# A change to a kernel

A Trainium2 kernel in Tile. Each change is traced through the code before it is run; then its result is given, and at the end why.

## The inputs

From the reference program:

~~~python
D_MODEL = 1024
BATCH = 1
SEQ = 256
DEPTH = 2
GRID_W = 64
CTX_LEN = 256
EPS = 1e-6
POOL_WINDOWS = (2, 4, 8, 16)
POOL_GROUPS = 4
POOL_GROUP_DIM = D_MODEL // 16
POOL_WIDTH = POOL_GROUPS * POOL_GROUP_DIM
SGU_CHUNK = 128
SGU_HEADS = 4
SGU_HEAD_DIM = D_MODEL // 16
SGU_WIDTH = SGU_HEADS * SGU_HEAD_DIM
NA_HEAD_DIM = 64
NA_HEADS = D_MODEL // 128
NA_WIDTH = NA_HEADS * NA_HEAD_DIM
NA_KH = 8
NA_KW = 16
ROPE_THETA = 10000.0
N_BRANCH = 3
D_FF = 4 * D_MODEL
P_END = POOL_WIDTH
U_END = P_END + SGU_WIDTH
VS_END = U_END + SGU_WIDTH
Q_END = VS_END + NA_WIDTH
K_END = Q_END + NA_WIDTH
V_END = K_END + NA_WIDTH
PROJ_COLS = V_END + N_BRANCH * D_MODEL
SPLIT_POINTS = (P_END, U_END, VS_END, Q_END, K_END, V_END)
N_MIXERS = 3
D_FF_2 = 4 * D_MODEL
NORM_EPS = 1e-6
ROPE_BASE = 10000.0
A_HEADS = 8
A_DQK = D_MODEL // (2 * A_HEADS)
A_DV = D_MODEL // A_HEADS
A_CHUNK = 128
A_IN = 2 * A_HEADS * A_DQK + A_HEADS * A_DV + D_MODEL + 4 * A_HEADS
SWA_HEADS = 16
def setup_inputs(seed=0):
    out = dict(first_inputs(seed))
    for name, value in second_inputs(seed + 1).items():
        if name != "x":
            out[name + "_2"] = value
    return out
def setup_inputs(seed=0):
    import zlib
    import numpy as np
    out = dict(_drawn_inputs(seed))
    spreads = {}
    factors = {'na_rpb': 7.042,
     'norm_mix_2': 6.592,
     'norm_ffn_2': 4.599,
     'mlstm_head_norm_2': 8.0,
     'swa_sink_2': 8.0,
     'final_norm_2': 2.797}
    for name, (base, spread) in spreads.items():
        noise = np.random.default_rng([zlib.crc32(name.encode()), seed]).standard_normal(out[name].shape)
        drawn = base * np.exp(spread * noise) if base else spread * noise
        out[name] = jnp.asarray(drawn.astype(out[name].dtype))
    for name, factor in factors.items():
        out[name] = (out[name] * factor).astype(out[name].dtype)
    return out
~~~

## The kernel

This version passes the check below. Parts that the changes do not touch are left out, as marked.

~~~python
import numpy as np
import ml_dtypes
import concourse.bacc as bacc
import concourse.bass as bass
import concourse.tile as tile
from concourse import mybir
from concourse.bass_utils import run_bass_kernel_spmd
F32 = mybir.dt.float32
F32R = mybir.dt.float32r
BF16 = mybir.dt.bfloat16
AF = mybir.ActivationFunctionType
ALU = mybir.AluOpType
AX = mybir.AxisListType
P = 128
D = 1024
KT = 8
T = 512
L = 256
EPS = 1e-6
NEG = -1e30
PAD = 8
LP = L + 2 * PAD
CTX, LAT = 0, 1
class Builder:
# ... lines 25 to 31 stand in the diff
        self.xp = pool("xp", bufs=1)
        self.wp = pool("wp", bufs=1)
        self.pp = pool("pp", bufs=1, space=bass.MemoryType.PSUM)
# ... lines 35 to 51 stand in the diff
    def stt(self, out, a, scalar, b, op0, op1):
        return self.nc.vector.scalar_tensor_tensor(out, a, scalar, b, op0, op1)
    def mm(self, out, lhsT, rhs, start=True, stop=True, **kw):
        return self.nc.tensor.matmul(out, lhsT=lhsT, rhs=rhs, start=start, stop=stop, **kw)
    def tr(self, out, in_):
        k = in_.shape[0]
        return self.nc.tensor.transpose(out, in_, self.ident[:k, :k])
    def split(self, src, hi, lo):
        self.act(hi, src)
        self.nc.vector.tensor_sub(lo, src, hi.bitcast(F32))
    def wload(self, ap, kt):
        n = kt * P
        raw = self.wp.tile([P, n], F32, tag="raw", bufs=2, name=self.name("raw"))
        self.nc.sync.dma_start(raw, ap)
        hi = self.wp.tile([P, n], F32R, tag="whi", bufs=3, name=self.name("whi"))
# ... lines 67 to 69 left out
    def mm3(self, out, w, ks, xs, c0, c1):
        hi, lo = w
        last = len(ks) - 1
        for i, k in enumerate(ks):
            xh, xl = xs[i]
# ... lines 75 to 78 left out
    def group(self, tiles, ks_of, xs, cols, evac, mid=None):
        for a, e in cols:
            pss = [self.ps("mm")[:, :e - a] for _ in tiles]
            n = len(xs)
            for i in range(n):
                for ps, (d, w) in zip(pss, tiles):
                    k = ks_of(d)[i]
                    wh, wl = (x[:, k * P:(k + 1) * P] for x in w)
                    xh, xl = (x[:, a:e] for x in xs[i])
# ... lines 88 to 92 left out
            if mid:
                mid()
                mid = None
    def gemm(self, aps, xs, c0, evac, head=0, tail=0, order=(LAT, CTX), mid=None):
        kt, n = len(xs), len(aps)
        by_stream = [(L, T)] if c0 else [(s * L, (s + 1) * L) for s in order]
        i = 0
        while i < n:
            m = head if i == 0 else tail if i == n - tail else 1
            m = max(m, 1)
            tiles = [(i + j, self.wload(aps[i + j], kt)) for j in range(m)]
            last = i + m == n
            self.group(tiles, lambda d: range(kt), xs, by_stream if m > 1 else [(c0, T)], evac,
                       mid if last else None)
            self.drip()
            i += m
    def gemm2(self, aps, xs, c0, evac, tail=0, mid=None):
        n = len(aps)
        for i in range(n - tail):
            w = self.wload(aps[i], 8)
            for j in range(2):
                self.group([(2 * i + j, w)], lambda d: range(4 * (d % 2), 4 * (d % 2) + 4),
                           xs, [(c0, T)], evac)
            self.drip()
        if tail:
            ws = [self.wload(aps[i], 8) for i in range(n - tail, n)]
            for a, e in [(L, T)] if c0 else [(L, T), (0, L)]:
                for i, w in enumerate(ws):
                    for j in range(2):
                        d = 2 * (n - tail + i) + j
                        self.group([(d, w)], lambda d: range(4 * (d % 2), 4 * (d % 2) + 4),
                                   xs, [(a, e)], evac)
                if mid:
                    mid()
                    mid = None
    def load(self, pool, name, shape=None, dt=F32, tag=None):
        src = self.io[name]
# ... lines 130 to 132 left out
    def consts(self):
        nc, cp = self.nc, self.cp
        self.ident = self.load(cp, "ident")
# ... lines 136 to 147 left out
        for b in range(2):
# ... lines 149 to 152 left out
            ct = cp.tile([P, KT, 32], F32, name=f"ct{b}")
            nc.vector.memset(ct, 0.0)
            nc.vector.tensor_scalar_mul(ct[:, :, 0:2], th, 0.5)
            self.cT.append(ct)
        self.mod = [cp.tile([P, 6, KT, 2], F32, name=f"mod{i}") for i in range(4)]
    def mod_units(self, i, groups):
# ... lines 159 to 174 stand in the diff
                self.tr(pt[:, b, :], rows[:, b * P:(b + 1) * P])
            src = pt.rearrange("p b (g c) -> p g b c", g=4)[:, :, :, 0:2]
            bias = self.vec[i][:, 16 + cg * 8:16 + cg * 8 + 8]
            bias = bias.rearrange("p (g b) -> p g b", g=4).unsqueeze(3).to_broadcast([P, 4, 2, 2])
            dst = self.mod[i][:, cg].rearrange("p (g b) c -> p g b c", g=4)
            self.nc.vector.tensor_add(dst, src, bias)
        out = []
        for cg in groups:
            st = []
            out += [((i, cg), (lambda cg=cg, k=k, st=st: unit(cg, k, st))) for k in range(KT)]
        return out
    def drip(self, n=None):
# ... lines 187 to 197 stand in the diff
        sc = self.mod[i][:, 1 + 3 * which]
        a = self.cp.tile([P, KT, 2], F32, name=f"A{i}_{which}")
        g = self.vec[i][:, 8 * which:8 * which + 8].unsqueeze(2).to_broadcast([P, KT, 2])
        self.stt(a, sc, 1.0, g, ALU.add, ALU.mult)
        return a, self.mod[i][:, 3 * which]
    def rstd_rows(self, src):
# ... lines 204 to 210 stand in the diff
            else:
                nc.vector.tensor_add(acc, acc, sq)
        ps = self.ps("T", (P, 2))
        for j in range(2):
            self.mm(ps[:, j:j + 1], acc[:, j * P:(j + 1) * P], self.mean)
# ... lines 216 to 227 stand in the diff
        c0, c1 = s * L, (s + 1) * L
# ... lines 229 to 241 stand in the diff
                a, b = max(c0, s * L), min(c1, (s + 1) * L)
                if a < b:
# ... lines 244 to 250 stand in the diff
        hid = {}
        def up(q, head=0):
# ... lines 253 to 264 stand in the diff
            self.gemm([w1[4 * q + j] for j in range(4)], xs, c0, evac, head=head)
            hid[q] = hs
        def down(q, **kw):
            self.gemm2([w2[q, d] for d in range(4)], hid.pop(q), c0, self.add_to_h(g2), **kw)
        up(0, head=3)
        for q in range(1, 8):
            up(q)
            down(q - 1)
# ... lines 273 to 284 stand in the diff
        pt = self.ps("T", (P, 4, P))
        for j in range(n):
            self.tr(pt[:, j, :], src[:, c0 + j * P:c0 + (j + 1) * P])
        for j in range(n):
            self.act(dst(c0 // P + j), pt[:, j, :])
    def attend_lat(self, q, k, v, vcol, hb, bias, sink=None):
        nc = self.nc
        outs = []
        for qt in range(2):
            S = self.ps("S")
            self.mm(S, q[hb:hb + 64, L + qt * P:L + (qt + 1) * P], k[hb:hb + 64, :])
# ... lines 296 to 302 stand in the diff
                nc.vector.tensor_scalar_mul(mx[:, 2:3], mx[:, 1:2], -1.0)
            else:
# ... lines 305 to 321 stand in the diff
    def attend_ctx(self, q, k, hb):
        nc = self.nc
        S = self.ps("S", (P, 2, L))
        for qt in range(2):
            self.mm(S[:, qt, :], q[hb:hb + 64, qt * P:(qt + 1) * P], k[hb:hb + 64, :L])
# ... lines 327 to 351 stand in the diff
                for hh in range(2):
                    self.mm(o[64 * hh:64 * hh + 64, qt, :], v[b][:, vcols[hh]:vcols[hh] + 64],
                            pts[hh][qt][:, b, :], start=(b == 0), stop=(b == nb - 1))
        o = o.rearrange("p a b -> p (a b)")
        self.split(o, a[0][:, c0:c0 + L], a[1][:, c0:c0 + L])
def block1(b, ph, l, xs, after):
    nc, io = b.nc, b.io
    c0 = 0 if l == 0 else L
    segs = 2 if l == 0 else 1
    streams = (LAT, CTX)
    swT = b.load(ph, f"swT{l}", tag="swT")
    sgb = b.load(ph, f"sgb{l}", tag="sgb")
    wpl = b.load(ph, f"wpl{l}", tag="wpl")
    if l == 0:
        b.rope1 = b.load(ph, "rope1")
        b.perm1 = b.load(ph, "perm1")
# ... lines 368 to 402 stand in the diff
        for tt in range(2):
            for j in range(2):
                col = t2 * L + tt * P
                b.tr(pt[:, tt, j * P:(j + 1) * P], vs[j][:, col:col + P])
        for tt in range(2):
            st, mv, r = b.sm(6), b.sm(2), b.sm(2)
            nc.vector.bn_stats(st, pt[:, tt, :])
# ... lines 410 to 443 stand in the diff
        add(y[:, :, 2:270], x[:, :, 1:269], x[:, :, 3:271])
# ... lines 445 to 451 stand in the diff
            nc.gpsimd.tensor_mul(t[r0:r1, s0:], sr[r0:r1, :, PAD:PAD + L], ic)
        nc.gpsimd.tensor_sub(t[:, s0:], t[:, s0:], p[:, :, PAD:PAD + L])
        ps = b.ps("mm")[:, c0:]
        b.mm(ps, wpl[:, j, :], t.rearrange("p s t -> p (s t)")[:, c0:])
# ... lines 456 to 469 stand in the diff
        b.pair_out(pts, vt, (2 * j * 64, (2 * j + 1) * 64), a, L)
        if l == 0:
# ... lines 472 to 534 stand in the diff
            return
        b.act(kT[j - 1][:, a:e], ps, scale=0.125)
# ... lines 537 to 565 stand in the diff
        c = slice(j * P, (j + 1) * P)
        nc.vector.tensor_tensor_scan(M[:, c], b.ones[:64], e[:, c], m0[:, j:j + 1],
# ... lines 568 to 584 stand in the diff
    b.mm(pb, b.ones[:64], dg.rearrange("p a b -> p (a b)"))
    bc = ph.tile([P, 2, 4, 64], F32, name="bc")
    b.act(bc.rearrange("p a b c -> p (a b c)"), pb)
    dcol = ph.tile([P, 4, 2, 4], F32, name="dcol")
    for hh in range(2):
        r = slice(64 * hh, 64 * hh + 64)
        nc.vector.tensor_copy(
# ... lines 592 to 598 stand in the diff
        for c in range(4):
# ... lines 600 to 625 stand in the diff
            b.gemm([win[6 + j] for j in range(2)], xs, 0, evac_k)
        b.gemm([win[2 * hf + j] for j in range(2)], xs, 0,
               lambda j, ps, a, e: b.act(qT[j][:, a:e], ps))
        for c in range(4):
            nc.gpsimd.memset(v1[c][:, :, P:P + 1], 1.0)
# ... lines 631 to 641 stand in the diff
                        kw[:, 2 * p:2 * p + 2, :],
                        kt[p][:, c * P:(c + 1) * P].rearrange("p (h d) -> p h d", d=64),
                        cols[:, 1, c, r0:r0 + 2].unsqueeze(2).to_broadcast([P, 2, 64]))
                for p in range(2):
                    pc = b.ps("mm", (P, 129), s="kv")
                    for hh in range(2):
                        b.mm(pc[64 * hh:64 * hh + 64, :], kw[:, 2 * p + hh, :],
                             v1[c][:, 2 * p + hh, :])
                    if j == 0:
                        b.act(Cs[0][:, dr, p, :], pc)
                    else:
                        b.stt(Cs[j][:, dr, p, :], Cs[j - 1][:, dr, p, :],
# ... lines 654 to 660 stand in the diff
            S = b.ps("S", (P, 4, P))
            for c in range(4):
                cc = slice(c * P, (c + 1) * P)
                b.mm(S[:, c, :], kT[j][r, cc], qT[j][r, cc])
            for dr in range(2):
# ... lines 666 to 684 stand in the diff
                nc.vector.tensor_mul(W, W, S)
                for c2 in range(2):
                    pn = b.ps("mm", (P, 2, 129), s="num")
                    for cc in range(2):
                        c = 2 * c2 + cc
                        b.mm(pn[:, cc, :], W[:, c, :], v1[c][:, h4, :],
# ... lines 691 to 700 left out
                    for cc in range(2):
                        dst = hs[2 * c2 + cc][:, h4, :]
                        if dr == 0:
                            b.act(dst, pn[:, cc, :P], scale=dn[:, 4 + cc:5 + cc])
                        else:
                            b.stt(dst, pn[:, cc, :P], dn[:, 4 + cc:5 + cc], dst,
                                  ALU.mult, ALU.add)
# ... lines 708 to 721 stand in the diff
    prj = project(0)
    hs = [heads(0, prj[0], prj[1], prj[3], states(0, prj[2], prj[3]))]
# ... lines 724 to 746 stand in the diff
    rope2 = b.load(ph, "rope2")
    perm2 = b.load(ph, "perm2")
# ... lines 749 to 778 stand in the diff
                                    lambda qt: band[:, qt, :], sink[:, 2 * t + hh:2 * t + hh + 1]))
            vc.append((2 * (t // 4) + hh) * 64)
# ... lines 781 to 790 stand in the diff
        b = Builder(tc, io, stack)
        nc = tc.nc
# ... lines 793 to 811 stand in the diff
            b.rate = 0.0
            xs2 = []
# ... lines 814 to 820 stand in the diff
        A, S = xs2.pop()
        R = b.rstd_rows(lambda k: b.h[:, k, L:])
        for k in range(KT):
            hv = b.h[:, k, L:]
            b.stt(hv, hv, b.fin[:, k:k + 1], R, ALU.mult, ALU.mult)
        b.norm(xs2, LAT, A, S)
# ... lines 827 to 840 stand in the diff
    k, n = w.shape
    return w.reshape(k // P, P, n // P, P).transpose(2, 1, 0, 3).reshape(n // P, P, k)
def _pairs(w):
    t = _tiles(w.reshape(-1, 512, D)[0]) if w.shape[0] == 512 else None
    if t is None:
        return np.stack([_pairs(x) for x in w.reshape(-1, 512, D)])
# ... lines 847 to 851 left out
def _rope_tables(first):
    t = np.arange(L)
    r, c = (t // 64).astype(np.float32), (t % 64).astype(np.float32)
    inv = (np.float32(10000.0) ** (-np.arange(16, dtype=np.float32) / 16)).astype(np.float32)
    ang = np.concatenate([r[:, None] * inv, c[:, None] * inv], -1).astype(np.float32)
    cos, sin = np.cos(ang).T, np.sin(ang).T
# ... lines 858 to 864 stand in the diff
        if first:
            src, sg = (j + 1, -1.0) if j % 2 == 0 else (j - 1, 1.0)
        else:
            src, sg = (j + 32, -1.0) if j < 32 else (j - 32, 1.0)
        perm[h + src, i] = sg
    return tab, perm
def _rpb(rpb):
    t = np.arange(L)
    r, c = t // 64, t % 64
    st = np.clip(c - 8, 0, 48)
    ok = (c[None, :] >= st[:, None]) & (c[None, :] < st[:, None] + 16)
    dr = r[None, :] - r[:, None] + 7
    dc = np.clip(c[None, :] - c[:, None] + 15, 0, 30)
    return np.where(ok, rpb[:, dr, dc], np.float32(NEG)).reshape(8, 2, P, L)
def _layout(a):
# ... lines 880 to 893 left out
    for l in range(2):
# ... lines 895 to 907 left out
        wp = np.zeros((P, 2, P), np.float32)
# ... lines 909 to 925 left out
    w = a["mlstm_w_in_2"][0]
    wg = np.zeros((D, P), np.float32)
    for n, o in enumerate((0, 64, 32, 96)):
        wg[:, o:o + 8] = w[:, 3072 + 8 * n:3080 + 8 * n]
# ... lines 930 to 937 stand in the diff
    w = a["swa_w_in_2"][0]
    f["swin"] = _tiles(np.concatenate([w[:, qc], w[:, 1024:]], 1))
    f["swout"] = _tiles(a["swa_w_out_2"][0][qc])
    f["sink"] = np.tile(a["swa_sink_2"][0][order][None, :], (P, 1))
# ... lines 942 to 945 left out
def kernel(**inputs):
    arrays = _layout({n: np.asarray(v) for n, v in inputs.items()})
    nc = bacc.Bacc("TRN2", target_bir_lowering=False, num_devices=1)
    io = {n: nc.dram_tensor(n + "_in", v.shape, mybir.dt.from_np(v.dtype),
                            kind="ExternalInput").ap() for n, v in arrays.items()}
    io["out"] = nc.dram_tensor("out_T", (P, KT, L), F32, kind="ExternalOutput").ap()
# ... lines 952 to 956 left out
~~~

## The check

Each version is built for the chip and then run in the instruction-level simulator with its race detector on. The run must end, and the outputs must be finite and agree with the reference within bounds. A version can fail by a data race, a semaphore race, a deadlock, NaN or inf, wrong values, a read of memory that it has not written, or a refusal by the build. The simulator fills memory that was never written with NaN and refuses most reads of bytes that still belong to an earlier tile. Tile gives a tile its slot at its first write; tiles of one tag take their slots in the order in which the code first writes them, while other ready work may be reordered; a deadlock over slots is found when the kernel is built. The race detector takes semaphore waits and drains, with what follows from them, as order. Queue order serves between TensorE's matmuls and transposes, except in the row-tile case below; on another engine it does not order a compute instruction's write after an earlier compute instruction's read, whatever the distance. It also counts as data races, when nothing orders them, two engines on one PSUM bank and 32-partition quadrant, reads included; two matmuls from different row tiles of one tiling mode into one bank and quadrant; and two Pool instructions in which different Q7 cores both read or both write the same 16 partitions, the cores being counted from each operand's start partition. A wait on an engine's compute instruction covers its earlier compute instructions. Most reads of SBUF or PSUM bytes last written under another tensor's name are refused, padding included.

## Change 1, to the kernel above

~~~diff
--- before.py
+++ after.py
@@ -25,7 +25,7 @@
     def __init__(self, tc, io, stack):
         self.tc, self.nc, self.io = tc, tc.nc, io
         self.n = 0
-        self.pending, self.owed, self.rate = [], 0.0, 0.0
+        self.pending, self.owed, self.rate, self.last = [], 0.0, 0.0, None
         def pool(name, **kw):
             return stack.enter_context(tc.tile_pool(name=name, **kw))
         self.cp = pool("consts", bufs=1)
@@ -35,17 +35,15 @@
     def name(self, s):
         self.n += 1
         return f"{s}_{self.n}"
-    def X(self, shape=(P, T), dt=F32, s="x"):
-        return self.xp.tile(list(shape), dt, tag="X", bufs=48, name=self.name(s),
-                            padded_shape=None)
-    def T2(self, shape=(P, T), dt=F32, s="t2"):
-        return self.xp.tile(list(shape), dt, tag="T2", bufs=10, name=self.name(s))
-    def T1(self, shape=(P, L), dt=F32, s="t1"):
-        return self.xp.tile(list(shape), dt, tag="T1", bufs=10, name=self.name(s))
+    SLOTS = {"A": 16, "B": 16, "Y": 8, "G": 2, "Q": 15, "E": 2, "W": 4, "T1": 10}
+    def t(self, tag, shape=(P, T), dt=F32):
+        return self.xp.tile(list(shape), dt, tag=tag, bufs=self.SLOTS[tag], name=self.name(tag))
+    def T1(self, shape=(P, L)):
+        return self.t("T1", shape)
     def sm(self, n, s="sm"):
         return self.xp.tile([P, n], F32, tag="sm", bufs=24, name=self.name(s))
     def ps(self, tag, shape=(P, T), s=None):
-        bufs = {"mm": 3, "S": 2, "T": 2, "md": 1}[tag]
+        bufs = {"mm": 3, "S": 2, "T": 2, "acc": 1}[tag]
         return self.pp.tile(list(shape), F32, tag=tag, bufs=bufs, name=self.name(s or tag))
     def act(self, out, in_, func=AF.Copy, **kw):
         return self.nc.scalar.activation(out, in_, func, **kw)
@@ -159,16 +157,16 @@
         w, ct = self.io[f"wmod{i}"], self.cT[i // 2]
         def unit(cg, k, st):
             if k == 0:
-                st.append(self.ps("md", (P, L)))
+                st.append(self.ps("acc", (P, L)))
             ps = st[0]
-            raw = self.wp.tile([P, 1024], F32, tag="mraw", bufs=2, name=self.name("mraw"))
+            raw = self.wp.tile([P, 1024], F32, tag="mraw", bufs=1, name=self.name("mraw"))
             self.nc.sync.dma_start(raw, w[k * P:(k + 1) * P, cg * 1024:(cg + 1) * 1024])
             for g in range(4):
                 self.mm(ps[32 * g:32 * g + 32, :], ct[:, k, :], raw[:, g * L:(g + 1) * L],
                         start=(k == 0), stop=(k == KT - 1))
             if k < KT - 1:
                 return
-            rows = self.T1(s="mrow")
+            rows = self.T1()
             self.act(rows, ps)
             pt = self.ps("T", (P, 2, P))
             for b in range(2):
@@ -187,11 +185,17 @@
         self.owed += self.rate if n is None else n
         while self.owed >= 1 and self.pending:
             self.owed -= 1
-            self.pending.pop(0)[1]()
+            self.one()
         self.owed = min(self.owed, 1.0)
+    def one(self):
+        self.last, unit = self.pending.pop(0)
+        unit()
+    def whole(self):
+        if self.pending and self.pending[0][0] == self.last:
+            self.need(*self.last)
     def need(self, i, cg):
         while any(key == (i, cg) for key, _ in self.pending):
-            self.pending.pop(0)[1]()
+            self.one()
     def scales(self, i, which):
         self.need(i, 3 * which)
         self.need(i, 1 + 3 * which)
@@ -204,7 +208,7 @@
         nc = self.nc
         acc = None
         for k in range(KT):
-            sq = self.T1(s="sq")
+            sq = self.T1()
             self.act(sq, src(k), AF.Square)
             if acc is None:
                 acc = sq
@@ -216,12 +220,12 @@
         v, r = self.sm(2), self.sm(2)
         nc.vector.tensor_scalar(v, ps, EPS, None, ALU.add)
         nc.gpsimd.tensor_tensor(r, v, self.m05[:, :2], ALU.pow)
-        dg = self.T1((P, 2, P), s="dg")
+        dg = self.T1((P, 2, P))
         for j in range(2):
             nc.vector.tensor_scalar_mul(dg[:, j], self.ident, r[:, j:j + 1])
         pr = self.ps("T", (P, L))
         self.mm(pr, self.ones, dg.rearrange("p a b -> p (a b)"))
-        R = self.T1(s="R")
+        R = self.T1()
         self.act(R, pr)
         return R
     def norm(self, xs, s, A, S):
@@ -229,13 +233,13 @@
         R = self.rstd_rows(lambda k: self.h[:, k, c0:c1])
         for k in range(KT):
             xh, xl = xs[k]
-            t = self.T1(s="nt")
+            t = self.T1()
             self.stt(t, self.h[:, k, c0:c1], A[:, k, s:s + 1], R, ALU.mult, ALU.mult)
             self.act(xh[:, c0:c1], t, AF.Identity, bias=S[:, k, s:s + 1])
             self.stt(xl[:, c0:c1], t, S[:, k, s:s + 1], xh[:, c0:c1].bitcast(F32),
                      ALU.add, ALU.subtract)
-    def new_xs(self, n=KT):
-        return [(self.X(dt=F32R, s="xh"), self.X(dt=F32R, s="xl")) for _ in range(n)]
+    def new_xs(self, tag, n=KT):
+        return [(self.t(tag, dt=F32R), self.t(tag, dt=F32R)) for _ in range(n)]
     def add_to_h(self, g):
         def evac(d, ps, c0, c1):
             for s in range(2):
@@ -244,7 +248,7 @@
                     hv = self.h[:, d, a:b]
                     self.stt(hv, ps[:, a - c0:b - c0], g[:, d, s:s + 1], hv, ALU.mult, ALU.add)
         return evac
-    def mlp(self, i, xs, c0, mid=None, before_last=None):
+    def mlp(self, i, xs, c0, tag, mid=None, before_last=None):
         w1, w2 = self.io[f"ff1_{i}"], self.io[f"ff2_{i}"]
         self.need(i, 5)
         g2 = self.mod[i][:, 5]
@@ -253,12 +257,12 @@
             hs = []
             def evac(j, ps, a, b):
                 n = b - a
-                r = self.T2(s="r")[:, :n]
+                r = self.t("Q")[:, :n]
                 self.act(r, ps, AF.Relu)
-                sq = self.T2(s="r2")[:, :n]
+                sq = self.t("Q")[:, :n]
                 self.nc.vector.tensor_mul(sq, r, r)
                 if j == len(hs):
-                    hs.append((self.X(dt=F32R, s="hh"), self.X(dt=F32R, s="hl")))
+                    hs.extend(self.new_xs(tag, 1))
                 hi, lo = hs[j]
                 self.act(hi[:, a:b], r, AF.Square)
                 self.nc.vector.tensor_sub(lo[:, a:b], sq, hi[:, a:b].bitcast(F32))
@@ -273,12 +277,12 @@
         if before_last:
             before_last()
         down(7, tail=3, mid=mid)
-    def rope(self, dst, src, perm, tab, q):
+    def rope(self, dst, src, perm, tab):
         ps = self.ps("T", (P, L))
         self.mm(ps, perm, src)
-        t1, t2 = self.T1(s="ro"), self.T1(s="ro")
-        self.nc.gpsimd.tensor_mul(t1, src, tab[:, 2 * q, :])
-        self.nc.vector.tensor_mul(t2, ps, tab[:, 2 * q + 1, :])
+        t1, t2 = self.T1(), self.T1()
+        self.nc.gpsimd.tensor_mul(t1, src, tab[:, 0, :])
+        self.nc.vector.tensor_mul(t2, ps, tab[:, 1, :])
         self.nc.vector.tensor_add(dst, t1, t2)
     def to_tokens(self, src, dst, c0):
         n = (T - c0) // P
@@ -296,7 +300,7 @@
             mx = self.sm(4)
             nc.vector.reduce_max(mx[:, 0:1], S[:, :L], axis=AX.X)
             ne = L + (1 if sink is not None else 0)
-            Sb = self.T1((P, L + 1), s="Sb")
+            Sb = self.T1((P, L + 1))
             nc.vector.tensor_tensor_reduce(Sb[:, :L], S[:, L:], bias(qt), 1.0, mx[:, 0:1],
                                            ALU.add, ALU.max, mx[:, 1:2])
             if sink is None:
@@ -305,17 +309,17 @@
                 nc.gpsimd.tensor_scalar_add(Sb[:, L:L + 1], sink, 0.0)
                 nc.vector.tensor_scalar(mx[:, 2:3], mx[:, 1:2], sink, -1.0, ALU.max, ALU.mult)
             den = self.sm(3)
-            e = self.T2((P, T + 1), s="pr")
+            e = self.t("E", (P, T + 1))
             self.act(e[:, :L], S[:, :L], AF.Exp, bias=mx[:, 2:3], accum_out=den[:, 0:1])
             self.act(e[:, L:L + ne], Sb[:, :ne], AF.Exp, bias=mx[:, 2:3], accum_out=den[:, 1:2])
             nc.vector.tensor_add(den[:, 2:3], den[:, 0:1], den[:, 1:2])
             nc.vector.reciprocal(den[:, 0:1], den[:, 2:3])
-            pn = self.T2(s="pn")
-            nc.vector.tensor_scalar_mul(pn, e[:, :T], den[:, 0:1])
+            pn = e[:, :T]
+            nc.vector.tensor_scalar_mul(pn, pn, den[:, 0:1])
             pt = self.ps("T", (P, 4, P))
             for b in range(4):
                 self.tr(pt[:, b, :], pn[:, b * P:(b + 1) * P])
-            pT = self.T2((P, 4, P), s="pT")
+            pT = self.t("W", (P, 4, P))
             self.act(pT, pt)
             outs.append(pT)
         return outs
@@ -327,25 +331,24 @@
         mx, den = self.sm(4), self.sm(4)
         nc.vector.reduce_max(mx[:, 0:2], S, axis=AX.X)
         nc.vector.tensor_scalar_mul(mx[:, 2:4], mx[:, 0:2], -1.0)
-        e = self.T2((P, T + 1), s="pr")
+        e = self.t("E", (P, T + 1))
         for qt in range(2):
             self.act(e[:, qt * L:(qt + 1) * L], S[:, qt, :], AF.Exp, bias=mx[:, 2 + qt:3 + qt],
                      accum_out=den[:, qt:qt + 1])
         nc.vector.reciprocal(den[:, 2:4], den[:, 0:2])
-        pn = self.T2((P, 2, L), s="pn")
+        pn = e[:, :T].rearrange("p (a b) -> p a b", a=2)
         for qt in range(2):
-            nc.vector.tensor_scalar_mul(pn[:, qt, :], e[:, qt * L:(qt + 1) * L],
-                                        den[:, 2 + qt:3 + qt])
+            nc.vector.tensor_scalar_mul(pn[:, qt, :], pn[:, qt, :], den[:, 2 + qt:3 + qt])
         outs = []
         pt = self.ps("T", (P, 2, 2, P))
         for qt in range(2):
             for b in range(2):
                 self.tr(pt[:, qt, b, :], pn[:, qt, b * P:(b + 1) * P])
-        pT = self.T2((P, 4, P), s="pT")
+        pT = self.t("W", (P, 4, P))
         self.act(pT, pt.rearrange("p a b c -> p (a b) c"))
         return [pT[:, 0:2, :], pT[:, 2:4, :]]
     def pair_out(self, pts, v, vcols, a, c0):
-        o = self.ps("mm", (P, 2, P), s="pv")
+        o = self.ps("acc", (P, 2, P), s="pv")
         nb = pts[0][0].shape[1]
         for qt in range(2):
             for b in range(nb):
@@ -368,35 +371,42 @@
         b.icnt = b.load(ph, "icnt")
     pscale = b.vec[l][:, 64:66]
     win = io[f"win{l}"]
-    kT = [b.X(s="kT") for _ in range(4)]
-    qT = [b.X(s="qT") for _ in range(4)]
-    vt = [b.X(s="v") for _ in range(4)]
+    kq = [b.t("Q") for _ in range(8)]
+    kT, qT = kq[0::2], kq[1::2]
+    vt = [b.t("Q") for _ in range(4)]
     def evac_k(j, ps, a, e):
         if a < L:
             b.act(kT[j][:, :L], ps[:, :L - a])
         if e > L:
-            t = b.T1(s="kx")
+            t = b.T1()
             b.act(t, ps[:, max(L - a, 0):])
-            b.rope(kT[j][:, L:], t, b.perm1, b.rope1, 1)
+            b.rope(kT[j][:, L:], t, b.perm1, b.rope1)
     def evac_q(j, ps, a, e):
         if a < L:
             b.act(qT[j][:, :L], ps[:, :L - a], scale=0.125)
-        t = b.T1(s="qx")
-        b.act(t, ps[:, max(L - a, 0):])
-        b.rope(qT[j][:, L:], t, b.perm1, b.rope1, 0)
+        t = b.T1()
+        b.act(t, ps[:, max(L - a, 0):], scale=0.125)
+        b.rope(qT[j][:, L:], t, b.perm1, b.rope1)
     def evac_v(j, ps, a, e):
-        t = b.T2(s="vT")
+        t = b.t("G")
         b.act(t[:, a:e], ps)
         b.to_tokens(t, lambda i: vt[i][:, j * P:(j + 1) * P], a)
     b.gemm([win[10 + j] for j in range(4)], xs, 0, evac_k, head=3, order=streams)
+    pads = [b.t("Y", (P, 2, LP)) for _ in range(2)]
+    def evac_p(j, ps, a, e):
+        for s in range(c0 // L, 2):
+            nc.gpsimd.memset(pads[j][:, s, :PAD], 0.0)
+            nc.gpsimd.memset(pads[j][:, s, PAD + L:], 0.0)
+        b.act(pads[j][:, c0 // L:, PAD:PAD + L], ps.rearrange("p (s t) -> p s t", t=L))
+    b.gemm([win[j] for j in range(2)], xs, c0, evac_p)
+    vs = [b.t("B") for _ in range(2)]
+    b.gemm([win[4 + j] for j in range(2)], xs, c0,
+           lambda j, ps, a, e: b.act(vs[j][:, a:e], ps))
+    u = [b.t("B") for _ in range(2)]
+    b.gemm([win[2 + j] for j in range(2)], xs, c0,
+           lambda j, ps, a, e: b.act(u[j][:, a:e], ps))
     b.gemm([win[14 + j] for j in range(4)], xs, 0, evac_v)
     b.gemm([win[6 + j] for j in range(4)], xs, c0, evac_q)
-    vs = [b.T2(s="vs") for _ in range(2)]
-    b.gemm([win[4 + j] for j in range(2)], xs, c0,
-           lambda j, ps, a, e: b.act(vs[j][:, a:e], ps))
-    u = [b.X(s="u") for _ in range(2)]
-    b.gemm([win[2 + j] for j in range(2)], xs, c0,
-           lambda j, ps, a, e: b.act(u[j][:, a:e], ps))
     vn = {}
     for t2 in range(c0 // L, 2):
         pt = b.ps("T", (P, 2, L))
@@ -410,34 +420,27 @@
             nc.vector.bn_aggr(mv, st)
             nc.vector.tensor_scalar(r[:, 0:1], mv[:, 1:2], EPS, None, ALU.add)
             nc.gpsimd.tensor_tensor(r[:, 1:2], r[:, 0:1], b.m05[:, :1], ALU.pow)
-            t = b.T1(s="vn")
+            t = b.T1()
             nc.vector.tensor_scalar(t, pt[:, tt, :], mv[:, 0:1], r[:, 1:2], ALU.subtract, ALU.mult)
             vn[2 * t2 + tt] = t
-    br = b.new_xs(4)
+    br = b.new_xs("B", 4)
     for j in range(2):
         pm = b.ps("mm", (P, 4, P))
         for c in sorted(vn):
             for hh in range(2):
                 hd = 2 * j + hh
                 b.mm(pm[64 * hh:64 * hh + 64, c, :], vn[c][:, hd * 64:(hd + 1) * 64], swT[:, hd, :])
-        t = b.T2((P, 4, P), s="mx")
+        t = b.t("B", (P, 4, P))
         f = c0 // P
         nc.vector.tensor_add(t[:, f:, :], pm[:, f:, :],
                              sgb[:, j, :].unsqueeze(1).to_broadcast([P, 4 - f, P]))
         t = t.rearrange("p a b -> p (a b)")[:, c0:]
         nc.gpsimd.tensor_mul(t, t, u[j][:, c0:])
         b.split(t, br[2 + j][0][:, c0:], br[2 + j][1][:, c0:])
-    pads = [b.X((P, 2, LP), s="pad") for _ in range(2)]
-    def evac_p(j, ps, a, e):
-        for s in range(c0 // L, 2):
-            nc.gpsimd.memset(pads[j][:, s, :PAD], 0.0)
-            nc.gpsimd.memset(pads[j][:, s, PAD + L:], 0.0)
-        b.act(pads[j][:, c0 // L:, PAD:PAD + L], ps.rearrange("p (s t) -> p s t", t=L))
-    b.gemm([win[j] for j in range(2)], xs, c0, evac_p)
     for j in range(2):
         s0 = c0 // L
         p = pads[j][:, s0:]
-        lev = [b.X((P, 2, LP), s="lv") for _ in range(2)]
+        lev = [b.t("Y", (P, 2, LP)) for _ in range(2)]
         x, y = lev[0][:, s0:], lev[1][:, s0:]
         add = nc.gpsimd.tensor_add
         add(x[:, :, 1:272], p[:, :, 0:271], p[:, :, 1:272])
@@ -445,7 +448,7 @@
         if j == 1:
             add(x[:, :, 4:268], y[:, :, 2:266], y[:, :, 6:270])
             add(y[:, :, 8:264], x[:, :, 4:260], x[:, :, 12:268])
-        t = b.T2((P, 2, L), s="pl")
+        t = b.t("B", (P, 2, L))
         for half, sr in ((0, x), (1, y)):
             r0, r1 = 64 * half, 64 * half + 64
             ic = b.icnt[r0:r1, j, :].unsqueeze(1).to_broadcast([64, segs, L])
@@ -456,14 +459,15 @@
         hi, lo = br[j][0][:, c0:], br[j][1][:, c0:]
         b.act(hi, ps, scale=pscale[:, j:j + 1])
         b.stt(lo, ps, pscale[:, j:j + 1], hi.bitcast(F32), ALU.mult, ALU.subtract)
+    b.whole()
     at = []
     for j in range(4):
-        a = (b.X(dt=F32R, s="ah"), b.X(dt=F32R, s="al"))
+        a = b.new_xs("Q", 1)[0]
         pts = []
         for hh in range(2):
             hd = 2 * j + hh
             def bias(qt, hd=hd):
-                t = b.T1(s="bias")
+                t = b.T1()
                 nc.sync.dma_start(t, io[f"rpb{l}"][hd, qt])
                 return t
             pts.append(b.attend_lat(qT[j], kT[j], vt, hd * 64, 64 * hh, bias))
@@ -472,63 +476,67 @@
             pts = [b.attend_ctx(qT[j], kT[j], 64 * hh) for hh in range(2)]
             b.pair_out(pts, vt, (2 * j * 64, (2 * j + 1) * 64), a, 0)
         at.append(a)
-    y = [b.X(s="y") for _ in range(8)]
+    y = [b.t("Y") for _ in range(8)]
     n = T - c0
     def gate(col, dst):
         b.gemm([win[col]], xs, c0, lambda j, ps, a, e: b.act(dst, ps, AF.Tanh, scale=0.5))
+    b.rate, rate = 0.0, b.rate
     for d2 in range(4):
-        tt = []
-        for d in (2 * d2, 2 * d2 + 1):
-            tp, tg = b.T2(s="tp")[:, :n], b.T2(s="tg")[:, :n]
-            gate(18 + d, tp)
-            gate(26 + d, tg)
-            tt.append((tp, tg))
+        ds = (2 * d2, 2 * d2 + 1)
+        gs = [b.t("G") for _ in range(2)]
+        for j, d in enumerate(ds):
+            gate(18 + d, y[d][:, c0:])
+            gate(26 + d, gs[j][:, c0:])
         w = b.wload(io[f"wps{l}"][d2], 8)
-        for j, (tp, tg) in enumerate(tt):
-            yd = y[2 * d2 + j][:, c0:]
+        for j, d in enumerate(ds):
+            yd, tg = y[d][:, c0:], gs[j][:, c0:]
             ps = b.ps("mm")[:, :n]
             b.mm3(ps, w, range(4 * j, 4 * j + 2), br[0:2], c0, T)
-            b.stt(yd, tp, 1.0, ps, ALU.add, ALU.mult)
+            b.stt(yd, yd, 1.0, ps, ALU.add, ALU.mult)
             ps = b.ps("mm")[:, :n]
             b.mm3(ps, w, range(4 * j + 2, 4 * j + 4), br[2:4], c0, T)
             b.stt(tg, tg, 1.0, ps, ALU.add, ALU.mult)
             nc.gpsimd.tensor_add(yd, yd, tg)
-    ga = [b.X(s="ga") for _ in range(8)]
-    for d in range(8):
-        gate(34 + d, ga[d][:, c0:])
-    ys = b.new_xs()
-    def evac_a(d, ps, a, e):
-        t = b.T2(s="ya")[:, :n]
-        b.stt(t, ga[d][:, c0:], 1.0, ps, ALU.add, ALU.mult)
-        nc.gpsimd.tensor_add(t, t, y[d][:, c0:])
-        b.split(t, ys[d][0][:, c0:], ys[d][1][:, c0:])
-    b.gemm2([io[f"wao{l}"][d] for d in range(4)], at, c0, evac_a)
+    b.rate = rate
+    ys = b.new_xs("B")
+    for d2 in range(4):
+        ds = (2 * d2, 2 * d2 + 1)
+        ga = [b.t("G") for _ in range(2)]
+        for j, d in enumerate(ds):
+            gate(34 + d, ga[j][:, c0:])
+        def evac_a(j, ps, a, e):
+            d, t = ds[j], ga[j][:, c0:]
+            b.stt(t, t, 1.0, ps, ALU.add, ALU.mult)
+            nc.gpsimd.tensor_add(t, t, y[d][:, c0:])
+            b.split(t, ys[d][0][:, c0:], ys[d][1][:, c0:])
+        b.gemm2([io[f"wao{l}"][d2]], at, c0, evac_a)
     b.need(l, 2)
     g1 = b.cp.tile([P, KT, 2], F32, name=f"g1_{l}")
     nc.vector.tensor_scalar_mul(g1, b.mod[l][:, 2], 0.5)
     A, S = b.scales(l, 1)
-    xs = b.new_xs()
+    xs = b.new_xs("A")
     b.gemm([io[f"wo{l}"][d] for d in range(8)], ys, c0, b.add_to_h(g1), tail=3,
            mid=lambda: b.norm(xs, LAT, A, S))
     if l == 0:
         b.norm(xs, CTX, A, S)
     b.drip(4)
-    b.mlp(l, xs, c0, **after)
+    b.mlp(l, xs, c0, "B", **after)
 def block2_mlstm(b, ph, xs, after):
     nc, io = b.nc, b.io
     i = 2
     streams = (CTX, LAT)
     mask = b.load(ph, "cmask", dt=BF16)
-    identr = ph.tile([P, P], F32R, name="identr")
-    nc.vector.tensor_copy(identr, b.ident)
+    pick = ph.tile([P, 64], F32R, name="pick")
+    nc.vector.tensor_add(pick, b.ident[:, :64], b.ident[:, 64:])
     identb = ph.tile([P, P], BF16, name="identb")
     nc.vector.tensor_copy(identb, b.ident)
     win = io["mwin"]
     gb = b.vec[i][:, 64:65]
     hn = b.cp.tile([P, 8], F32, name="hn")
     nc.vector.tensor_scalar_mul(hn, b.vec[i][:, 65:73], 0.5)
-    gs = b.X(s="gates")
-    kT, qT, kt = ([b.X(s=n) for _ in range(2)] for n in ("kT", "qT", "kt"))
+    gs = b.t("G")
+    kT, qT, kt = ([b.t("Q") for _ in range(2)] for _ in range(3))
+    v1 = [b.t("Q", (P, 4, 129)) for _ in range(4)]
     def evac_first(j, ps, a, e):
         if j == 0:
             b.act(gs[:, a:e], ps, AF.Identity, bias=gb)
@@ -537,29 +545,29 @@
         if e == T:
             b.to_tokens(kT[j - 1], lambda c: kt[j - 1][:, c * P:(c + 1) * P], 0)
     b.gemm([win[24], win[4], win[5]], xs, 0, evac_first, head=3, order=streams)
-    first = kT, qT, kt
+    first = kT, qT, kt, v1
     def back(t):
         return t.rearrange("p (s t) -> p s t", s=2)[:, :, ::-1]
     def fore(t):
         return t.rearrange("p (s t) -> p s t", s=2)
     chunk = ((0, 1, 2, 3), (1, 0, 3, 2))
-    def row(s, dt=F32):
-        return b.T2((64, T), dt, s=s)
-    ax = b.T2(s="ax")
+    def row(tag):
+        return b.t(tag, (64, T))
+    ax = b.t("E")
     b.stt(ax[64:], gs[64:], -1.0, gs[64:], ALU.mult, ALU.min)
     b.act(ax[64:], ax[64:], AF.Exp)
     b.act(ax[64:], ax[64:], AF.Ln, bias=b.ones[64:, 0:1])
-    lf = row("lf")
+    lf = row("E")
     b.stt(lf[0:32], gs[64:96], 0.0, ax[64:96], ALU.min, ALU.subtract)
     b.stt(fore(lf[32:64]), back(gs[96:128]), 0.0, back(ax[96:128]), ALU.min, ALU.subtract)
-    bt, e = row("bt"), row("e")
+    bt, e = row("W"), row("W")
     for j in range(4):
         c = slice(j * P, (j + 1) * P)
         nc.vector.tensor_tensor_scan(bt[:, c], b.ones[:64], lf[:, c], 0.0, ALU.mult, ALU.add)
     nc.vector.tensor_sub(e[0:32], gs[0:32], bt[0:32])
     nc.vector.tensor_copy(fore(e[32:64]), back(gs[32:64]))
     nc.vector.tensor_sub(e[32:64], e[32:64], bt[32:64])
-    M = row("M")
+    M = row("W")
     m0 = ph.tile([64, 5], F32, name="m0")
     nc.vector.memset(m0, 0.0)
     for j in range(4):
@@ -568,17 +576,16 @@
                                      ALU.mult, ALU.max)
         nc.vector.tensor_add(m0[:, j + 1:j + 2], bt[:, (j + 1) * P - 1:(j + 1) * P],
                              M[:, (j + 1) * P - 1:(j + 1) * P])
-    nh = b.X((64, T), F32R, s="nh")
-    nl = b.X((64, T), F32R, s="nl")
-    b.act(nh, M, scale=-1.0)
-    b.stt(nl, M, -1.0, nh.bitcast(F32), ALU.mult, ALU.subtract)
+    nM = ph.tile([P, T], F32R, name="nM")
+    b.act(nM[:64], M, scale=-1.0)
+    b.stt(nM[64:], M, -1.0, nM[:64].bitcast(F32), ALU.mult, ALU.subtract)
     nml = ph.tile([64, 4], F32, name="nml")
     nc.vector.tensor_scalar_mul(nml, M.rearrange("p (j t) -> p j t", t=P)[:, :, P - 1], -1.0)
     md = ph.tile([64, 2, 4], F32, name="md")
     nc.vector.tensor_copy(md[:, 0], m0[:, 0:4])
     nc.vector.tensor_add(md[:, 1], m0[:, 0:4], nml)
     b.act(md[:, 1], md[:, 1], AF.Exp)
-    dg = b.T2((64, 8, 64), s="dg")
+    dg = b.t("E", (64, 8, 64))
     nc.vector.tensor_mul(dg, b.ident[:64, :64].unsqueeze(1).to_broadcast([64, 8, 64]),
                          md.rearrange("p a b -> p (a b)").unsqueeze(2).to_broadcast([64, 8, 64]))
     pb = b.ps("T")
@@ -592,7 +599,7 @@
             dcol[r], bc[r, 1].rearrange("p j (g a b) -> p j g a b", g=2, b=2)[:, :, :, 0:4, hh])
     cols = ph.tile([P, 3, 4, 64], F32, name="cols")
     def to_cols(src, n):
-        nat = row("nat")
+        nat = row("E")
         nc.vector.tensor_copy(nat[0:32], src[0:32])
         nc.vector.tensor_copy(fore(nat[32:64]), back(src[32:64]))
         pt = b.ps("T", (P, 4, 64))
@@ -600,26 +607,29 @@
             b.tr(pt[:, c, :], nat[:, c * P:(c + 1) * P])
         b.act(cols[:, n], pt)
     to_cols(e, 0)
-    ws = row("ws")
+    ws = row("W")
     nc.vector.memset(ws[:, 3 * P:], 0.0)
     for j in range(3):
         c = slice(j * P, (j + 1) * P)
         b.act(ws[:, c], e[:, c], AF.Exp, bias=nml[:, j:j + 1])
     to_cols(ws, 1)
-    mt = row("mt")
+    mt = bt
     nc.vector.tensor_add(mt, bt, M)
     b.act(mt, mt, AF.Exp, scale=-1.0)
     to_cols(mt, 2)
     def project(hf):
-        kT, qT, kt = first if hf == 0 else ([b.X(s=n) for _ in range(2)]
-                                            for n in ("kT", "qT", "kt"))
-        v1 = [b.X((P, 4, 129), s="v1") for _ in range(4)]
+        if hf == 0:
+            kT, qT, kt, v1 = first
+        else:
+            kT, qT = ([b.t("Y") for _ in range(2)] for _ in range(2))
+            kt = [b.t("Q") for _ in range(2)]
+            v1 = [b.t("Y", (P, 4, 129)) for _ in range(4)]
         def evac_k(j, ps, a, e):
             b.act(kT[j][:, a:e], ps, scale=0.125)
             if e == T:
                 b.to_tokens(kT[j], lambda c: kt[j][:, c * P:(c + 1) * P], 0)
         def evac_v(j, ps, a, e):
-            t = b.T2(s="vT")
+            t = b.t("G")
             b.act(t, ps)
             b.to_tokens(t, lambda c: v1[c][:, j, 0:P], 0)
         if hf:
@@ -631,11 +641,11 @@
         b.gemm([win[8 + 4 * hf + j] for j in range(4)], xs, 0, evac_v)
         return kT, qT, kt, v1
     def states(hf, kt, v1):
-        Cs = [b.X((P, 2, 2, 129), s="C") for _ in range(3)]
+        Cs = [b.t("Q", (P, 2, 2, 129)) for _ in range(3)]
         for dr in range(2):
             for j in range(3):
                 c = chunk[dr][j]
-                kw = b.T1((P, 4, 64), s="kw")
+                kw = b.T1((P, 4, 64))
                 for p in range(2):
                     r0 = 32 * dr + 4 * hf + 2 * p
                     nc.gpsimd.tensor_mul(
@@ -654,7 +664,7 @@
                               dcol[:, j, dr, 2 * hf + p:2 * hf + p + 1], pc, ALU.mult, ALU.add)
         return Cs
     def heads(hf, kT, qT, v1, Cs):
-        hs = [b.X((P, 4, P), s="hs") for _ in range(4)]
+        hs = [b.t("B", (P, 4, P)) for _ in range(4)]
         for h4 in range(4):
             hd, j, hb = 4 * hf + h4, h4 // 2, 64 * (h4 % 2)
             r = slice(hb, hb + 64)
@@ -666,19 +676,16 @@
                 rr = 32 * dr + hd
                 step = chunk[dr]
                 pm = b.ps("T")
-                sel = identr[:64, rr:rr + 1].to_broadcast([64, P])
-                fl = (fore, back)[dr]
-                b.mm(pm, sel, fl(nh), start=True, stop=False)
-                b.mm(pm, sel, fl(nl), start=False, stop=True)
-                qs = b.T2(s="qs")
+                b.mm(pm, pick[:, rr:rr + 1].to_broadcast([P, P]), (fore, back)[dr](nM))
+                qs = b.t("E")
                 for c in range(4):
                     if step[c]:
                         cc = slice(c * P, (c + 1) * P)
                         b.act(qs[r, cc], pm[r, cc], AF.Exp, bias=bc[r, 0, step[c], rr:rr + 1])
                 for cc in ((slice(P, T),), (slice(0, P), slice(2 * P, T)))[dr]:
                     nc.vector.tensor_mul(qs[r, cc], qs[r, cc], qT[j][r, cc])
-                b.mm(pm, identb, mask[:, dr, :], start=False, stop=True, skip_group_check=True)
-                W = b.T2((P, 4, P), s="W")
+                b.mm(pm, identb, mask[:, dr, :].unsqueeze(1).to_broadcast([P, 4, P]), start=False, stop=True, skip_group_check=True)
+                W = b.t("W", (P, 4, P))
                 for c in range(4):
                     b.act(W[:, c, :], pm[:, c * P:(c + 1) * P], AF.Exp,
                           bias=cols[:, 0, c, rr:rr + 1])
@@ -708,14 +715,14 @@
         for c in range(4):
             ss, rs = b.sm(4), b.sm(8)
             for h4 in range(4):
-                jk = b.T1((P, P), s="jk")
+                jk = b.T1((P, P))
                 b.act(jk, hs[c][:, h4, :], AF.Square, accum_out=ss[:, h4:h4 + 1])
             nc.vector.tensor_scalar(rs[:, 0:4], ss, 1.0 / P, EPS, ALU.mult, ALU.add)
             nc.gpsimd.tensor_tensor(rs[:, 4:8], rs[:, 0:4], b.m05[:, :4], ALU.pow)
             nc.vector.tensor_mul(hs[c], hs[c], rs[:, 4:8].unsqueeze(2).to_broadcast([P, 4, P]))
         return hs
     def gates_out():
-        go = [b.X(s="go") for _ in range(8)]
+        go = [b.t("B") for _ in range(8)]
         b.gemm([win[16 + j] for j in range(8)], xs, 0,
                lambda j, ps, a, e: b.act(go[j][:, a:e], ps, AF.Tanh, scale=0.5))
         return go
@@ -724,23 +731,23 @@
     prj = project(1)
     hs.append(heads(1, prj[0], prj[1], prj[3], states(1, prj[2], prj[3])))
     go = gates_out()
-    ys = b.new_xs()
+    ys = b.new_xs("A")
     for hd in range(8):
         pt = b.ps("S")
         for c in range(4):
             b.tr(pt[:, c * P:(c + 1) * P], hs[hd // 4][c][:, hd % 4, :])
-        t = b.T2(s="yt")
+        t = b.t("E")
         b.stt(t, go[hd], 1.0, pt, ALU.add, ALU.mult)
         b.act(ys[hd][0], t, scale=hn[:, hd:hd + 1])
         b.stt(ys[hd][1], t, hn[:, hd:hd + 1], ys[hd][0].bitcast(F32), ALU.mult, ALU.subtract)
     b.need(i, 2)
     A, S = b.scales(i, 1)
-    xs = b.new_xs()
+    xs = b.new_xs("B")
     b.gemm([io["mwout"][d] for d in range(8)], ys, 0, b.add_to_h(b.mod[i][:, 2]), tail=3,
            mid=lambda: b.norm(xs, LAT, A, S))
     b.norm(xs, CTX, A, S)
     b.drip(4)
-    b.mlp(i, xs, 0, **after)
+    b.mlp(i, xs, 0, "A", **after)
 def block2_swa(b, ph, xs):
     nc, io = b.nc, b.io
     i = 3
@@ -749,30 +756,31 @@
     band = b.load(ph, "band")
     sink = b.load(ph, "sink")
     win = io["swin"]
-    qT = [b.X(s="qT") for _ in range(8)]
-    kT = [b.X(s="kT") for _ in range(2)]
-    vt = [b.X((P, L), s="v") for _ in range(4)]
+    qT = [b.t("Q") for _ in range(8)]
+    kT = [b.t("Q") for _ in range(2)]
+    vt = [b.t("Q", (P, L)) for _ in range(4)]
     def evac_k(j, ps, a, e):
         if a < L:
             b.act(kT[j][:, :L], ps[:, :L - a])
         if e > L:
-            t = b.T1(s="kx")
+            t = b.T1()
             b.act(t, ps[:, max(L - a, 0):])
-            b.rope(kT[j][:, L:], t, perm2, rope2, 1)
+            b.rope(kT[j][:, L:], t, perm2, rope2)
     def evac_q(j, ps, a, e):
-        t = b.T1(s="qx")
-        b.act(t, ps)
-        b.rope(qT[j][:, L:], t, perm2, rope2, 0)
+        t = b.T1()
+        b.act(t, ps, scale=0.125)
+        b.rope(qT[j][:, L:], t, perm2, rope2)
     def evac_v(j, ps, a, e):
-        t = b.T2(s="vT")
+        t = b.t("G")
         b.act(t[:, a:e], ps)
         b.to_tokens(t, lambda c: vt[c][:, j * P:(j + 1) * P], a)
     b.gemm([win[8 + j] for j in range(2)], xs, 0, evac_k, head=2)
     b.gemm([win[10 + j] for j in range(2)], xs, 0, evac_v)
     b.gemm([win[j] for j in range(8)], xs, L, evac_q)
+    b.whole()
     at = []
     for t in range(8):
-        a = (b.X(dt=F32R, s="ah"), b.X(dt=F32R, s="al"))
+        a = b.new_xs("A", 1)[0]
         pts, vc = [], []
         for hh in range(2):
             pts.append(b.attend_lat(qT[t], kT[t // 4], vt, 0, 64 * hh,
@@ -781,10 +789,10 @@
         b.pair_out(pts, vt, vc, a, L)
         at.append(a)
     A, S = b.scales(i, 1)
-    xs = b.new_xs()
+    xs = b.new_xs("B")
     b.gemm([io["swout"][d] for d in range(8)], at, L, b.add_to_h(b.mod[i][:, 2]))
     b.norm(xs, LAT, A, S)
-    b.mlp(i, xs, L)
+    b.mlp(i, xs, L, "A")
 def build(tc, io):
     from contextlib import ExitStack
     with ExitStack() as stack:
@@ -793,19 +801,19 @@
         b.consts()
         b.pending = [u for i in range(4) for u in b.mod_units(i, range(6))]
         A, S = b.scales(0, 0)
-        xs = b.new_xs()
+        xs = b.new_xs("A")
         for s in (LAT, CTX):
             b.norm(xs, s, A, S)
         b.rate = 1.0
-        def follow(i):
+        def follow(i, tag):
             st = {}
             def mid():
                 st["AS"] = b.scales(i, 0)
-                st["xs"] = b.new_xs()
+                st["xs"] = b.new_xs(tag)
                 b.norm(st["xs"], LAT, *st["AS"])
             return st, mid
         with tc.tile_pool(name="b1", bufs=1) as ph:
-            st, mid = follow(1)
+            st, mid = follow(1, "A")
             block1(b, ph, 0, xs, dict(mid=mid))
             b.norm(st["xs"], CTX, *st["AS"])
             b.drip(4)
@@ -814,7 +822,7 @@
             def own_context():
                 nc.sync.dma_start(b.h[:, :, :L], io["ctx2T"])
                 A, S = b.scales(2, 0)
-                xs2.extend(b.new_xs())
+                xs2.extend(b.new_xs("A"))
                 b.norm(xs2, CTX, A, S)
                 xs2.append((A, S))
             block1(b, ph, 1, st["xs"], dict(before_last=own_context))
@@ -827,14 +835,14 @@
         b.drip(8)
         b.rate = 0.6
         with tc.tile_pool(name="b2", bufs=1) as ph:
-            st, mid = follow(3)
+            st, mid = follow(3, "B")
             block2_mlstm(b, ph, xs2, dict(mid=mid))
             b.norm(st["xs"], CTX, *st["AS"])
         with tc.tile_pool(name="b3", bufs=1) as ph:
             block2_swa(b, ph, st["xs"])
         R = b.rstd_rows(lambda k: b.h[:, k, L:])
         for k in range(KT):
-            t = b.T1(s="out")
+            t = b.T1()
             b.stt(t, b.h[:, k, L:], b.fin[:, 8 + k:9 + k], R, ALU.mult, ALU.mult)
             nc.sync.dma_start(io["out"][:, k, :], t)
 def _tiles(w):
@@ -858,7 +866,7 @@
     f = np.arange(64)
     idx = f // 2 if first else f % 32
     c1, s1 = np.tile(cos[idx], (2, 1)), np.tile(sin[idx], (2, 1))
-    tab = np.stack([c1 / 8, s1 / 8, c1, s1], 1).astype(np.float32)
+    tab = np.stack([c1, s1], 1).astype(np.float32)
     perm = np.zeros((P, P), np.float32)
     for i in range(P):
         h, j = i // 64 * 64, i % 64
@@ -930,8 +938,7 @@
     f["mwin"] = _tiles(np.concatenate([w[:, :3072], wg], 1))
     f["mwout"] = _tiles(a["mlstm_w_out_2"][0])
     s, t = np.arange(P)[:, None], np.arange(P)[None, :]
-    cm = np.stack([np.tile(np.where(s <= t, 0.0, NEG), (1, 4)),
-                   np.tile(np.where(s >= t, 0.0, NEG), (1, 4))], 1)
+    cm = np.stack([np.where(s <= t, 0.0, NEG), np.where(s >= t, 0.0, NEG)], 1)
     f["cmask"] = cm.astype(ml_dtypes.bfloat16)
     order = [hd for t in range(8) for hd in ((t % 4) + 8 * (t // 4), (t % 4) + 4 + 8 * (t // 4))]
     qc = np.concatenate([np.arange(hd * 64, hd * 64 + 64) for hd in order])
~~~

### Trace

**Step 1. Hunks in order.**
- Tags: `X` (48 slots), `T2` (10) become A16, B16, Y8, G2, Q15, E2, W4; T1 stays at 10.
- PSUM: `md` (1 bank) becomes `acc` (1), and `pair_out` moves from `mm` to `acc`.
- `mraw` goes from 2 buffers to 1. `one()`, `whole()` and `last` are new.
- `mlp` takes a tag for its hidden tiles; r and sq are in Q.
- `rope` drops index `q`; the table is two rows; 1/8 moves into the activation before it.
- `attend_*`: `pn` becomes a view of `e`, in place; `pT` is in W.
- `block1`: projections are reordered, gates write straight into `y`, and `ga` is per pair.
- `block2_mlstm`: `nh`/`nl` become `nM` of 128 partitions, `identr` becomes `pick`, the mask becomes a broadcast, and `mt` becomes `bt`.
- `block2_swa`, `build` and the host tables follow.

**Step 2. Space.** Does the new set fit? Per partition, rounded to 32 bytes, the old X plus T2 is 48·2176 + 10·2080 = 125248. The new set is A 32768, B 32768, Y 8·2176 = 17408, G 4096, Q 15·2080 = 31200, E 4160, W 8192, sum 130592. That is +5344, less 4096 for `mraw`: +1248. In b1 `rope1` falls from 4096 to 2048, net −800. In b2 `cmask` saves 1536, `identr` to `pick` saves 256 and `nM` adds 2048, net +1504. The b2 pool now holds about 8416 (mask 512, pick 256, identb 256, nM 2048, bc 2048, cols 3072, small ones). With the +1248 it reaches 9664, below the former b1 pool of about 10752 on the same base. The peak therefore falls, and the passing version fitted at the higher figure. PSUM is 3+2+2+1 = 8 banks.

**Step 3. `acc`, one buffer, two users.** Can `pair_out` wait on a modulation group that is still open? A group opens at k=0 with `st.append(self.ps("acc", (P, L)))` and closes after k=7. If drips stop at k=3 and attention then writes `o`, the slot is held by code that comes later: a build deadlock. `b.whole()` stands before `at = []` in `block1` and `block2_swa`. `one()` sets `last` to the popped key; if `pending[0][0] == self.last`, `need` runs the rest. If k=7 was the last one run, the keys differ and nothing is open. Inside the attention loops no `gemm`, `drip` or `need` occurs. Closed.

**Step 4. Q in `block1`.** `kT` takes 4, `vt` 4, `qT` 4: 12. For j=0 `a` makes 14. For j=1 the hi tile takes the 15th, and lo takes the slot of `kT[0]` or `qT[0]`, whose last readers are the j=0 `attend_ctx` (l=0) or `attend_lat` (l=1), earlier in code. For j=3: 2+4+6+2 = 14. `mlp`'s r and sq come after `at` has been read by `gemm2`.

**Step 5. A and B in `block1`.** A starts with 16 `xs`. B takes vs 2, u 2, mx 2, br 8, pl 2, at most 16 even if none were freed. `ys` (16 B) is first written in `evac_a`, after the last `mm3` on `br`. The next `xs` in A is written in `mid` of the `wo` gemm, after the last gate read the old `xs`. `mlp` puts hidden tiles in B, 8 per `up`, two sets live: 16; `ys` is dead by then. `follow(1,"A")` and `own_context` write A only after `up(7)`, the last reader of `xs`; `down(7)` reads B.

**Step 6. Y, G, E, W.** Y: pads 2, lev 2+2 = 6, then `y` 8 after `tensor_sub` has read the pads. G: two `gs` per d2, each freed by `nc.gpsimd.tensor_add(yd, yd, tg)`, whose matmuls precede the next pair's gates. `ga` is freed by `split`. `evac_a` receives j in {0,1} because the list has one element, so `ds[j]` and `range(4*(d%2),…)` agree. W: two heads times two `pT` is 4, all read by `pair_out` before the next j. E: each `e` is freed by its transposes. No cycle turns up.

**Step 7. In-place `pn`.** With a sink, column 512 of `e` is written but not part of `e[:, :T]`; the sum reaches `den` through `accum_out` first. The multiply reads and writes identical addresses, not a shifted overlap, so the two-port mode's hazard does not arise. In `attend_ctx`, `a=2` gives `pn[:, qt, :]` over the same 256 columns as before.

**Step 8. Rope.** The scale is linear: 0.125 on `t` reaches both `perm` and `src`. `kT` is unscaled, as before with rows 2 and 3. The table is (128, 2, 256), indices 0 and 1.

**Step 9. `nM` and `pick`.** `nM[:64]` is written by ScalarE; then VectorE reads `M` and `nM[:64]`, both at partition 0, and writes `nM[64:]`. The Trainium skill's VectorE page on two Vector instructions warns about two SBUF inputs in different quadrants; both inputs start in quadrant 0 here. `pick[p, c]` is 1 for p = c and p = c+64, so column rr (below 64) sums hi and lo at K=128. Both operands are F32R. One start=True matmul writes all 512 columns of `pm`.

Does the mask still add? The PSUM page says a matmul without `first_mm` adds where the bits are set; the first matmul set them in every quadrant and column. `mask[:, dr, :]` repeated four times equals the old `np.tile`; `cmask` is (P, 2, P). The moving operand is 512 elements, one bank.

**Step 10. mLSTM slots.** Q: kT, qT, kt 6, v1 4, C 3 = 13; `project(1)` adds kt 2 = 15 exactly. The second C set needs 3, and the first half's tiles are dead after `heads(0)`. Y: kT, qT 4 and v1 4 = 8. B: hs 8 + go 8 = 16. `ys` in A follows the last read of `xs` in `gates_out`. The MLP then swaps: `xs` in B, hidden in A, `follow(3,"B")` after `up(7)`.
W: bt, e, M, ws = 4, with `mt = bt` needing none; `bt`'s other readers (`m0`, `e`) come before the overwrite. E: ax, lf, then dg and nat follow their last readers. `gs` holds one G and dies before `evac_v`.

**Step 11. SWA and remaining places.** Q: 8+2+4 = 14. `at` takes 16 A; the MLP's `xs` is in B after the old `xs` was read, hidden in A after `at`. `mraw` with one buffer only makes each load wait for the previous unit's matmuls, which are earlier on the PE. `b.rate, rate = 0.0, b.rate` evaluates the right side first, so the rate is restored. Left-out lines that might name `X` or `T2` cannot be checked.

**Step 12. Weighing.** No fault was found. The riskiest new access is `pair_out`'s claim on the single `acc` bank; `b.whole()` closes it, with Q's exact 15 next, closed by the deaths of the first half's tiles after `heads(0)`. The forecast is a pass.

Verdict before the run: it passes the check (chance of passing: 86 in 100).

### Result

The version passed the check.

## Why change 1 passed

A near version deadlocked:

~~~text
DeadlockException: Deadlock detected!
Tile mraw_2424_12344 (needed by I-12345, InstDMACopy from kernel.py::163) is waiting for a slot of tag 'mraw' of pool 'wp' (bufs=1); all of that tag's slots are held by mraw_1933_9799.
Tile pv_1567_7943 (needed by I-7944, InstMatmult from kernel.py::53) is waiting for a slot of tag 'acc' of pool 'pp' (bufs=1); all of that tag's slots are held by acc_1281_6612.
Tile W_1577_7985 (needed by I-7986, InstActivation from kernel.py::49) is waiting for a slot of tag 'W' of pool 'xp' (bufs=4); all of that tag's slots are held by W_1542_7872, W_1550_7895, W_1558_7918, W_1566_7941.
[cut]
~~~

From that version to this one:

~~~diff
--- before.py
+++ after.py
@@ -26,5 +26,5 @@
         self.tc, self.nc, self.io = tc, tc.nc, io
         self.n = 0
-        self.pending, self.owed, self.rate = [], 0.0, 0.0
+        self.pending, self.owed, self.rate, self.last = [], 0.0, 0.0, None
         def pool(name, **kw):
             return stack.enter_context(tc.tile_pool(name=name, **kw))
@@ -186,9 +186,15 @@
         while self.owed >= 1 and self.pending:
             self.owed -= 1
-            self.pending.pop(0)[1]()
+            self.one()
         self.owed = min(self.owed, 1.0)
+    def one(self):
+        self.last, unit = self.pending.pop(0)
+        unit()
+    def whole(self):
+        if self.pending and self.pending[0][0] == self.last:
+            self.need(*self.last)
     def need(self, i, cg):
         while any(key == (i, cg) for key, _ in self.pending):
-            self.pending.pop(0)[1]()
+            self.one()
     def scales(self, i, which):
         self.need(i, 3 * which)
@@ -454,4 +460,5 @@
         b.act(hi, ps, scale=pscale[:, j:j + 1])
         b.stt(lo, ps, pscale[:, j:j + 1], hi.bitcast(F32), ALU.mult, ALU.subtract)
+    b.whole()
     at = []
     for j in range(4):
@@ -771,4 +778,5 @@
     b.gemm([win[10 + j] for j in range(2)], xs, 0, evac_v)
     b.gemm([win[j] for j in range(8)], xs, L, evac_q)
+    b.whole()
     at = []
     for t in range(8):
~~~

The place most likely to break is the one-bank tag `acc`: `st.append(self.ps("acc", (P, L)))` holds it across eight units, and `pair_out` now takes `o` from the same tag. The units are paced by `drip`, so attention can begin with a group half done. That group's remaining matmuls then come later in the code than `pair_out`, whose tile cannot get a slot until they finish and `self.act(rows, ps)` has read the group; `rows` is a T1 tile, first written after the attention's T1 tiles.

`b.whole()` before `at = []` prevents this. `one()` records the key, and if the next pending unit has it, `need` finishes the group. No `gemm`, `drip` or `need` follows inside the attention loops.

The near version lacks exactly these lines. Its message has `pv_1567_7943` waiting for `acc`, held by `acc_1281_6612`; `W_1577_7985` waits because four W tiles still need `pair_out`. The W names are 8 apart, as `attend_lat` with its bias tile makes them, and `W_1577` comes ten names after `pv_1567`: two for `a` and eight more. That fits `block1` with l=1. `mraw_2424_12344` is likely a consequence; the message is cut.

The rule, that a tile waits until its tag's slot is released, comes from the message and the check's text. The base kernel was safe because `md` and `pair_out`'s `mm` were separate tags.

On a chip. No chip run of this version is shown, and a pass in the simulator leaves that open.

The trace in hindsight. Step 3 decided it: it asked whether an open group could block `pair_out`, and closed that with `b.whole()`. Recounted: 130592 − 125248 = 5344, less 4096 is 1248; PSUM 3+2+2+1 = 8; Q reaches 15 in `block2_mlstm` and 14 in `block2_swa`; W needs 2·2 = 4. Step 2's "about 10752" rests on shapes of loaded constants that are not printed, and step 11 left open whether hidden lines name `X` or `T2`. The pass settles that the tiles fit and that no such line stops the build or the run; it does not confirm the figure itself. It also settles, for the simulator, the accumulation of the broadcast mask and the in-place `pn`.

To carry over. When a one-buffer PSUM tag that an interleaved, resumable accumulation holds is given a second user, check that every path to that user first completes the open group and that nothing reopens one before the user is done.
